# A change to a kernel

A Trainium2 kernel in raw Bass. Each change is traced through the code before it is run; then its result is given, and at the end why.

## The inputs

From the reference program:

~~~python
D_MODEL = 1024
BATCH = 1
SEQ = 1024
DEPTH = 2
SSM_WIDTH = D_MODEL // 2
SSM_GROUP = 16
SSM_GROUPS = SSM_WIDTH // SSM_GROUP
SSM_STATE = 64
DT_MIN = 1e-3
DT_MAX = 1e-1
N_HEADS = 8
QK_NOPE = 64
QK_ROPE = 32
QK_DIM = QK_NOPE + QK_ROPE
V_DIM = 64
Q_LORA = 256
KV_LORA = 128
ROPE_BASE = 10000.0
Q_BLOCK = 128
D_FF = -(-8 * D_MODEL // (3 * 256)) * 256
N_MOD = 6
EPS = 1e-6
IN_SIZES = (SSM_WIDTH, Q_LORA, KV_LORA, QK_ROPE, D_MODEL, D_MODEL)
IN_COLS = SSM_WIDTH + Q_LORA + KV_LORA + QK_ROPE + 2 * D_MODEL
kernel_name = "hybrid_s5_mla_adaln_trunk"
~~~

The reference program's inputs, by name, type and shape:

~~~text
x: float32 [1, 1024, 1024]
c: float32 [1, 1024]
positions: int32 [1, 1024]
w_ada: float32 [2, 1024, 6144]
b_ada: float32 [2, 6144]
norm1_g: float32 [2, 1024]
w_in: float32 [2, 1024, 2976]
ssm_a_re: float32 [2, 32, 64]
ssm_a_im: float32 [2, 32, 64]
ssm_log_dt: float32 [2, 32]
ssm_b_re: float32 [2, 32, 64, 16]
ssm_b_im: float32 [2, 32, 64, 16]
ssm_c_re: float32 [2, 32, 16, 64]
ssm_c_im: float32 [2, 32, 16, 64]
ssm_d: float32 [2, 512]
w_glu: float32 [2, 512, 512]
b_glu: float32 [2, 512]
w_a_out: float32 [2, 512, 1024]
q_norm_g: float32 [2, 256]
w_uq: float32 [2, 256, 768]
kv_norm_g: float32 [2, 128]
w_uk: float32 [2, 128, 512]
w_uv: float32 [2, 128, 512]
w_b_out: float32 [2, 512, 1024]
w_out: float32 [2, 1024, 1024]
norm2_g: float32 [2, 1024]
w_gate: float32 [2, 1024, 2816]
w_up: float32 [2, 1024, 2816]
w_down: float32 [2, 2816, 1024]
final_g: float32 [1024]
~~~

## The kernel

This version passes the check below. Parts that the changes do not touch are left out, as marked.

~~~python
from contextlib import ExitStack
import math
import numpy as np
import concourse.bass as bass
from concourse import mybir
from concourse.alu_op_type import AluOpType as ALU
ACT = mybir.ActivationFunctionType
F32 = mybir.dt.float32
F32R = mybir.dt.float32r
BF16 = mybir.dt.bfloat16
I32 = mybir.dt.int32
P = 128
# ... lines 13 to 26 left out
    def __init__(self, sem, per_layer, before=0):
        self.sem, self.per_layer, self.before = sem, per_layer, before
# ... lines 29 to 43 left out
def trunk(nc, x, c, positions, w_ada, b_ada, norm1_g, w_in, ssm_a_re, ssm_a_im, ssm_log_dt, ssm_b_re,
# ... lines 45 to 47 left out
    SEQ = x.shape[1]
# ... lines 49 to 59 left out
    CHUNKS = FT // 2
    SPLIT = (0, SSM, SSM + Q_LORA, SSM + Q_LORA + KV_LORA, SSM + Q_LORA + KV_LORA + QK_ROPE)
    assert (D, SEQ, SSM, G, N_STATE, M, Q_LORA, KV_LORA, HEADS) == (1024, 1024, 512, 32, 64, 16, 256, 128, 8)
    assert CH * M == P and FT % 2 == 0 and CHUNKS % 2 == 1
    U_U = 0
    U_GATE = 4
    U_CKV, U_CQ, U_KR = 20, 21, 23
    LATENTS = ((2,), (0, 1))
    LATENT_ORDER = (2, 0, 1)
    U_HEAD = 24
    U_GLU = 32
    U_MERGE = 34
    U_OUT = 42
    U_FFN = 50
    UNITS = U_FFN + 3 * FT
    assert UNITS % 2 == 0
    xs_dram = nc.dram_tensor("xs_scratch", (P, KT, SEQ), F32, kind="Internal").ap()
    gate_dram = nc.dram_tensor("gate_scratch", (2 * KT, P, SEQ), F32, kind="Internal").ap()
    u_dram = nc.dram_tensor("u_scratch", (P, G, CH, M), F32, kind="Internal").ap()
    ctx = ExitStack()
    with ctx:
        base = (nc.sbuf_base + 63) // 64 * 64
        where = [base]
        itemsize = {F32: 4, F32R: 4, BF16: 2, I32: 4}
        def sb(name, shape, dt=F32):
            size = itemsize[dt] * int(np.prod(shape[1:]))
            t = nc.alloc_sbuf_tensor_at(name, list(shape), dt, offset=where[0])
            where[0] += (size + 31) // 32 * 32
            assert where[0] <= nc.sbuf_usable_end, (name, where[0])
            return t
        ident = sb("ident", [P, P])
        ones_col = sb("ones_col", [P, 1])
        mean_col = sb("mean_col", [P, 1])
        eps_col = sb("eps_col", [P, 1])
        sgn = sb("sgn", [P, 1])
        nsgn = sb("nsgn", [P, 1])
        rope_sb = sb("rope_sb", [P, ROPE_ROWS])
        cols = sb("cols", [P, DEPTH, ROWS])
        pcol = sb("pcol", [P, ROWS])
        c_act = sb("c_act", [P, KT])
        mod = sb("mod", [P, 6, KT])
        a1 = sb("a1", [P, KT])
        a2 = sb("a2", [P, KT])
        std = sb("std", [P, 2, TT])
        rstd = sb("rstd", [P, 2, TT])
        neg_max = sb("neg_max", [P, 2])
        row_sum = sb("row_sum", [P, 2])
        row_inv = sb("row_inv", [P, 2])
        mask = sb("mask", [P, TT, SEQ], BF16)
        tq = sb("tq", [P, SEQ])
        tk = sb("tk", [P, SEQ])
        raw = sb("raw", [P, 2, 1024])
        whi = sb("whi", [P, 2, 1024], F32R)
        wlo = sb("wlo", [P, 2, 1024], F32R)
        b_st = sb("b_st", [P, G, M])
        b_sw = sb("b_sw", [P, G, M])
        c_raw = sb("c_raw", [P, 2, 4, P])
        a_raw = sb("a_raw", [G, 2, 2, N_STATE])
        d_raw = sb("d_raw", [G, CH, M])
        ldt = sb("ldt", [P, G])
        zero = where[0]
        K = 1024
        def place(kib):
            where[0] = zero + kib * K
        place(0)
        ada_raw = sb("ada_raw", [P, 2, 1024])
        ada_acc = sb("ada_acc", [P, 1024])
        place(12)
        latn_hi = sb("latn_hi", [P, 3, SEQ], F32R)
        k_hi = sb("k_hi", [P, 2, SEQ], F32R)
        place(128)
        latn_lo = sb("latn_lo", [P, 3, SEQ], F32R)
        k_lo = sb("k_lo", [P, 2, SEQ], F32R)
        place(32)
        h_hi = sb("h_hi", [P, KT, SEQ], F32R)
        h_lo = sb("h_lo", [P, KT, SEQ], F32R)
        x_sb = sb("x_sb", [P, KT, SEQ])
        place(96)
        uc = sb("uc", [P, G, CH, M])
        place(96)
# ... lines 140 to 146 stand in the diff
        place(128)
        gst = sb("gst", [P, 2, SEQ])
        t_ring = sb("t_ring", [P, 2, SEQ])
        rb = sb("rb", [P, SEQ])
        place(0)
        v_hi = sb("v_hi", [P, TT, P], F32R)
        v_lo = sb("v_lo", [P, TT, P], F32R)
        q_f = sb("q_f", [P, SEQ])
        place(32)
        q_hi = sb("q_hi", [P, 2, SEQ], F32R)
        q_lo = sb("q_lo", [P, 2, SEQ], F32R)
        probs = sb("probs", [P, 3, SEQ])
        pt_hi = sb("pt_hi", [P, 2, TT, 2 * P], F32R)
        pt_lo = sb("pt_lo", [P, 2, TT, 2 * P], F32R)
        pt_f = sb("pt_f", [P, 2, HALF])
        assert where[0] <= zero + 96 * K
        place(96)
        o_hi = sb("o_hi", [P, PAIRS, SEQ], F32R)
        o_lo = sb("o_lo", [P, PAIRS, SEQ], F32R)
        place(0)
        yc = sb("yc", [P, CH, SSM])
        be = sb("be", [P, 2, 4, CH, M])
        m_v2 = sb("m_v2", [P, 2, 4, CH, M])
        m_1 = sb("m_1", [P, 2, 4, CH, M])
        m_2 = sb("m_2", [P, 2, 4, CH, M])
        m_tmp = sb("m_tmp", [P, 2, 4, CH, M])
        mt_1 = sb("mt_1", [P, 2, 4, P])
        mt_2 = sb("mt_2", [P, 2, 4, P])
        toe = sb("toe", [P, 2, 4, P])
        toe_col = sb("toe_col", [P, 4, M])
        shift = sb("shift", [P, P + (CH - 1) * M])
        ub = sb("ub", [P, 2, 4, P])
        ut = sb("ut", [P, 2, 4, NC])
        rot_b = sb("rot_b", [P, 2, 4, NC])
        z_tmp = sb("z_tmp", [P, 3, 4, NC])
        g_sb = sb("g_sb", [P, 4, NC])
        pq = sb("pq", [P, 2, 4, NC + 1])
        powers = sb("powers", [P, 2, 3, G, 16])
        pw_s = sb("pw_s", [P, 2, G, CH + 1])
        pw_down = sb("pw_down", [P, 4, G, CH])
        assert where[0] <= zero + 96 * K
        place(128)
        c_st = sb("c_st", [P, G, M])
        c_sw = sb("c_sw", [P, G, M])
        c_n = sb("c_n", [P, G, M])
        bb = sb("bb", [P, G, M])
        bb_sw = sb("bb_sw", [P, G, M])
        d_t = sb("d_t", [P, G])
        a_t = sb("a_t", [P, 2, G])
        sm = sb("sm", [P, 20, G])
        trig = sb("trig", [P, 6, G])
        assert where[0] <= zero + 148 * K
        place(16)
        yt = sb("yt", [P, 4, SEQ])
        y_hi = sb("y_hi", [P, 4, SEQ], F32R)
        y_lo = sb("y_lo", [P, 4, SEQ], F32R)
        glu_s = sb("glu_s", [P, 2, SEQ])
        place(0)
        yg_hi = sb("yg_hi", [P, 4, SEQ], F32R)
        place(128)
        yg_lo = sb("yg_lo", [P, 4, SEQ], F32R)
        m_sum = sb("m_sum", [P, SEQ])
        place(16)
        gl = sb("gl", [P, 2, SEQ])
        m_ab = sb("m_ab", [P, 2, SEQ])
        mg_hi = sb("mg_hi", [P, KT, SEQ], F32R)
        mg_lo = sb("mg_lo", [P, KT, SEQ], F32R)
        place(0)
        hid_hi = sb("hid_hi", [P, 2, 2, SEQ], F32R)
        hid_lo = sb("hid_lo", [P, 2, 2, SEQ], F32R)
        place(128)
        silu = sb("silu", [P, 2, SEQ])
        place(32)
        x_in = sb("x_in", [P, TT, D])
        prow = sb("prow", [P, DEPTH, P])
        pos_i = sb("pos_i", [P, SEQ], I32)
        pos_f = sb("pos_f", [P, SEQ])
        posq_i = sb("posq_i", [P, TT], I32)
        posq_i2 = sb("posq_i2", [P, TT], I32)
        posq_f = sb("posq_f", [P, 2, TT])
# ... lines 227 to 231 left out
        place(12)
# ... lines 233 to 235 left out
        place(32)
# ... lines 237 to 242 left out
        def count(name, per_layer, before=0, credit=0):
# ... lines 244 to 250 left out
        w_lo_done = count("w_lo_done", UNITS, credit=1)
# ... lines 252 to 295 left out
        kr_done = count("kr_done", 3)
        kr_hi_done = count("kr_hi_done", 2)
        kr_ready = count("kr_ready", 2)
# ... lines 299 to 305 left out
        q_rot = count("q_rot", 2 * PAIRS)
        q_hi_done = count("q_hi_done", 2 * PAIRS)
# ... lines 308 to 362 left out
        def wait(eng, counter, l, n):
            eng.wait_ge(counter.sem, counter.at(l, n))
# ... lines 365 to 369 left out
        def unit_ready(eng, l, n, q=0):
            eng.wait_ge(w_lo_done.sem, w_lo_done.at(l, n + 1) + 2 * q)
# ... lines 372 to 380 left out
        PLAIN = [(lambda t: t, lambda t: t)]
        HEAD = head_pieces(None)
# ... lines 383 to 398 left out
        def split_lo(pool, l, n, q=0, pieces=PLAIN):
            s = n % 2
            pool.wait_ge(w_hi_done.sem, w_hi_done.at(l, n + 1) + 2 * q)
            for dst, src in pieces:
                last = pool.tensor_tensor(dst(wlo[:, s, :]), src(raw[:, s, :]), dst(whi[:, s, :].bitcast(F32)),
                                          ALU.subtract)
            last.then_inc(w_lo_done.sem, 1)
        def load_unit(sp, l, n, parts, q=0):
            s = n % 2
            sp.wait_ge(w_lo_done.sem, w_lo_done.at(l, max(n - 1, 0)) + 2 * q)
# ... lines 409 to 430 left out
        def _(sp):
# ... lines 432 to 457 left out
            with sp.Fori(0, DEPTH) as l:
# ... lines 459 to 503 left out
                with sp.Fori(0, PAIRS) as i:
                    for j in range(2):
                        uq = w_uq[l][:, bass.ds((2 * i + j) * QK_DIM, QK_DIM)].rearrange("(k p) n -> p k n", p=P)
                        pair_w = (w_uk, w_uv)[j][l][:, bass.ds(i * P, P)]
                        load_unit(sp, l, U_HEAD + j,
# ... lines 509 to 517 left out
                apart(sp)
                with sp.Fori(0, 4) as i:
                    for j in range(2):
                        sp.wait_ge(s5_pe.sem, s5_pe.at(l, j) + 2 * i)
                        src = u_dram[:, bass.ds((2 * i + j) * 4, 4)].rearrange("c g j m -> c g (j m)")
                        sp.dma_start(ub[:, j, :, :], src).then_inc(ub_loaded[j].sem, 16)
                apart(sp)
                with sp.Fori(0, 4) as i:
                    for j in range(2):
                        col = bass.ds((2 * i + j) * P, P)
                        dst = raw[:, j, :].rearrange("p (k n) -> p k n", k=8)
                        load_unit(sp, l, U_MERGE + j,
                                  [(dst[:, 0:4, :], w_a_out[l][:, col].rearrange("(k p) n -> p k n", p=P)),
                                   (dst[:, 4:8, :], w_b_out[l][:, col].rearrange("(k p) n -> p k n", p=P))], i)
                        if j == 0:
                            wait(sp, glu_mul, l, 4)
                            wait(sp, gst_spilled[0], l, 16 * KT)
                            wait(sp, gst_spilled[1], l, 16 * KT)
                        sp.wait_ge(mg_free.sem, mg_free.at(l, j) + 2 * i)
                        for side in range(2):
                            src = gate_dram[bass.ds(2 * i + (j + side * KT), 1)].rearrange("o p n -> (o p) n")
                            sp.dma_start(gl[:, side, :], src).then_inc(gl_loaded.sem, 16)
                apart(sp)
                with sp.Fori(0, 2) as i:
                    for j in range(4):
                        load_unit(sp, l, U_OUT + j, tile_unit(j, w_out[l], bass.ds((i * 4 + j) * P, P)), 2 * i)
                        if j == 1:
                            wait(sp, unit_used, l, U_OUT)
                        for k in ((), range(0, 4), (4, 5), (6, 7))[j]:
                            load_ada(1 - l, bass.ds(i * D, D), k, l, ada_used.at(l, 4 * KT + k - 1) + KT * i)
                def ffn_unit(n, w, col):
                    return tile_unit(n, w[l], col)
                def down_unit(n, rows, d):
                    src = w_down[l][rows, d * 4 * P:(d + 1) * 4 * P].rearrange("(k p) n -> k p n", p=P)
                    return [(raw[:, n % 2, k * 4 * P:(k + 1) * 4 * P], src[k]) for k in range(2)]
                for a in range(2):
                    for w_i, w in enumerate((w_gate, w_up)):
                        n = U_FFN + 2 * a + w_i
                        load_unit(sp, l, n, ffn_unit(n, w, slice(a * P, (a + 1) * P)))
                apart(sp)
                with sp.Fori(0, (CHUNKS - 1) // 2) as i:
                    for cc in range(2):
                        n = U_FFN + 4 + 6 * cc
                        for a in range(2):
                            for w_i, w in enumerate((w_gate, w_up)):
                                col = bass.ds((i * 4 + (2 + 2 * cc + a)) * P, P)
                                load_unit(sp, l, n + 2 * a + w_i, ffn_unit(n + 2 * a + w_i, w, col), 6 * i)
                        for d in range(2):
                            rows = bass.ds((i * 4 + 2 * cc) * P, 2 * P)
                            load_unit(sp, l, n + 4 + d, down_unit(n + 4 + d, rows, d), 6 * i)
                for d in range(2):
                    rows = slice((FT - 2) * P, FT * P)
                    load_unit(sp, l, UNITS - 2 + d, down_unit(d, rows, d))
            for t in range(TT):
                sp.wait_ge(fin_ev.sem, t + 1)
                sp.dma_start(out[0, t * P:(t + 1) * P, :], o_row[:, t % 2, :]).then_inc(out_done[t % 2].sem, 16)
            for s in out_done:
                sp.wait_ge(s.sem, 16 * (TT // 2))
        @block.gpsimd
        def _(pool):
            pool.memset(ident[:, :], 0.0).then_inc(pool_const.sem, 1)
            pool.wait_ge(pool_const.sem, 1)
            pool.affine_select(out=ident[:, :], in_=ident[:, :], compare_op=ALU.not_equal, fill=1.0, base=0,
                               pattern=[[-1, P]], channel_multiplier=1).then_inc(pool_const.sem, 1)
            def add_squares(l, occ, k):
                n = (KT - 1) * occ + k
                wait(pool, sq_ready, l, KT * occ + k + 1)
                if k > 1:
                    wait(pool, sq_added, l, n - 1)
                pool.tensor_tensor(sq_sum[:, :], t_ring[:, 0, :] if k == 1 else sq_sum[:, :], t_ring[:, k % 2, :],
                                   ALU.add).then_inc(sq_added.sem, 1)
            for k in range(1, KT):
                add_squares(0, 0, k)
            with pool.Fori(0, DEPTH) as l:
                for n in range(U_GATE):
                    split_lo(pool, l, n)
                apart(pool)
                with pool.Fori(0, 4) as i:
                    for j in range(4):
                        split_lo(pool, l, U_GATE + j, 2 * i)
# ... lines 598 to 605 stand in the diff
                            if last_pair:
                                split_lo(pool, l, U_GLU + tile // 3)
                            else:
                                split_lo(pool, l, U_HEAD + 2 + tile // 3, i, HEAD)
                        pool.wait_ge(pt_hi_done.sem, pt_hi_done.at(l, 2 * tile + 2) + 32 * i)
                        apart(pool)
                        at = (slice(None), tile // 2 % 2, slice(4, 8), slice((tile % 2) * P, (tile % 2 + 1) * P))
                        whole = pt_f[:, tile % 2, :].rearrange("p (k n) -> p k n", k=4)
                        pool.tensor_copy(pt_hi[at], whole).then_inc(pt_split.sem, 1)
                        pool.wait_ge(pt_split.sem, pt_split.at(l, tile + 1) + 16 * i)
                        pool.tensor_tensor(pt_lo[at], whole, pt_hi[at].bitcast(F32), ALU.subtract)\
                            .then_inc(pt_ready[1].sem, 1)
                apart(pool)
                with pool.Fori(0, PAIRS - 1) as i:
                    attention_pair(i, False)
                attention_pair(PAIRS - 1, True)
                wait(pool, s5_dve, l, S5_DVE_STEPS)
                apart(pool)
                with pool.Fori(0, 4) as i:
                    for j in range(2):
                        pool.wait_ge(toe_mm.sem, toe_mm.at(l, j - 1) + 2 * i)
                        grp = bass.ds((i * 2 + j) * 4, 4)
                        step = [9 * j]
                        def by_powers(v, powers):
                            return v[:, grp, powers].unsqueeze(3).broadcast_to([P, 4, CH, M])
                        def by_channels(v):
                            return v[:, grp, :].unsqueeze(2).broadcast_to([P, 4, CH, M])
                        def combine(dst, p_a, v_a, p_b, v_b, powers, op):
                            pool.wait_ge(mat_step.sem, mat_step.at(l, step[0]) + 18 * i)
                            pool.tensor_tensor(m_tmp[:, 0], by_powers(p_a, powers), by_channels(v_a), ALU.mult)\
                                .then_inc(mat_step.sem, 1)
                            pool.tensor_tensor(m_tmp[:, 1], by_powers(p_b, powers), by_channels(v_b), ALU.mult)\
                                .then_inc(mat_step.sem, 1)
                            pool.wait_ge(mat_step.sem, mat_step.at(l, step[0] + 2) + 18 * i)
                            pool.tensor_tensor(dst, m_tmp[:, 0], m_tmp[:, 1], op).then_inc(mat_step.sem, 1)
                            step[0] += 3
                        down = slice(0, CH)
                        re, im, nre, sim = (pw_down[:, t] for t in range(4))
                        combine(be[:, j, :, :, :], re, bb, sim, bb_sw, down, ALU.add)
                        combine(m_v2[:, j], nre, bb_sw, im, bb, down, ALU.add)
                        up = slice(1, CH + 1)
                        (re, im), (nre, sim) = ((t[:, 0], t[:, 1]) for t in (abar_powers, pw_s))
                        pool.wait_ge(s5_pe.sem, s5_pe.at(l, j) + 2 * i)
                        combine(m_1[:, j], nre, c_st, im, c_sw, up, ALU.subtract)
                apart(pool)
                with pool.Fori(0, 4) as i:
                    for j in range(2):
                        split_lo(pool, l, U_MERGE + j, i)
                split_lo(pool, l, U_OUT)
                split_lo(pool, l, U_OUT + 1)
                for n in range(KT):
                    split_lo(pool, l, U_OUT + n + 2)
                    if n:
                        add_squares(l, 1, n)
                apart(pool)
                with pool.Fori(0, CHUNKS - 1) as i:
                    for j in range(6):
                        split_lo(pool, l, U_FFN + 2 + j, 3 * i)
                for n in range(UNITS - 4, UNITS):
                    split_lo(pool, l, n)
                for k in range(1, KT):
                    add_squares(l, 2, k)
        @block.tensor
        def _(pe):
            pe.wait_ge(pool_const.sem, 2)
            pe.wait_ge(const_loaded.sem, 16 * CONSTS)
            for d in range(DEPTH):
                last = pe.transpose(ps[:, 0, d * P:d * P + ROWS], prow[0:ROWS, d, :], ident[0:ROWS, 0:ROWS])
            last.then_inc(cols_mm.sem, 1)
            pe.wait_ge(x_in_loaded.sem, 16 * TT)
            for k in range(KT):
                b = 2 + 2 * (k % 2)
                if k >= 2:
                    pe.wait_ge((xt_act, xt_dve)[k % 2].sem, k // 2)
                for t in range(TT):
                    last = pe.transpose(ps[:, b + t // 4, (t % 4) * P:(t % 4 + 1) * P],
                                        x_in[:, t, k * P:(k + 1) * P], ident[:, 0:P])
                last.then_inc(xt_mm.sem, 1)
            def mod_products():
                for n in range(KT):
# ... lines 686 to 704 left out
            with pe.Fori(0, DEPTH) as l:
# ... lines 706 to 765 left out
                even, odd = U_HEAD % 2, 1 - U_HEAD % 2
# ... lines 767 to 772 left out
                def even_queries(i, ahead):
                    unit_ready(pe, l, U_HEAD + 2 * ahead, i)
# ... lines 775 to 784 left out
                def attention_pair(i, last_pair):
                    def scores(g):
                        head = g // 8
# ... lines 788 to 791 left out
                        for t in range(2):
                            kk = slice(t * HALF, (t + 1) * HALF)
                            first = pe.matmul(ps[:, b + t, :], q_hi[:, head, q], k_hi[:, head, kk], start=True, stop=False)
                            if t == 0 and g in (0, 3):
                                first.then_inc(unit_used.sem, 1)
                            pe.matmul(ps[:, b + t, :], q_hi[:, head, q], k_lo[:, head, kk], start=False, stop=False)
                            last = pe.matmul(ps[:, b + t, :], q_lo[:, head, q], k_hi[:, head, kk], start=False, stop=True)
# ... lines 799 to 826 left out
                    def values():
                        unit_ready(pe, l, U_HEAD + 1, i)
# ... lines 829 to 867 left out
                wait(pe, kr_ready, l, 2)
# ... lines 869 to 1042 left out
        def _(act):
# ... lines 1044 to 1074 left out
            with act.Fori(0, DEPTH) as l:
# ... lines 1076 to 1121 left out
                split_hi(act, l, U_CKV + 4, 0, HEAD)
# ... lines 1123 to 1129 left out
                split_hi(act, l, U_HEAD + 1, 0, HEAD)
                wait(act, kr_done, l, 3)
                for head in range(2):
                    copy(k_hi[64:P, head, :], kr_t[64:P, 0, :]).then_inc(kr_hi_done.sem, 1)
                def even_queries_and_keys(i, ahead):
# ... lines 1135 to 1137 left out
                    for head in range(2):
                        copy(k_hi[0:64, head, :], pair(2, 64 * head, 64 * head + 64)).then_inc(k_hi_done.sem, 1)
                def attention_pair(i, last_pair):
# ... lines 1141 to 1146 left out
                    for g in range(18):
# ... lines 1148 to 1177 left out
                        if g in (1, 4):
                            if last_pair:
                                split_hi(act, l, U_GLU + g // 4)
                            else:
                                split_hi(act, l, U_HEAD + 2 + g // 4, i, HEAD)
# ... lines 1183 to 1290 left out
        def _(dve):
            def lo_of(out, value, hi):
                return dve.tensor_tensor(out, value, hi.bitcast(F32), ALU.subtract)
# ... lines 1294 to 1304 left out
            def ada_product(l, n, k, at_q=0):
# ... lines 1306 to 1310 left out
                else:
                    last = dve.scalar_tensor_tensor(ada_acc[:, :], ada_raw[:, s, :], c_act[:, k:k + 1], ada_acc[:, :],
                                                    ALU.mult, ALU.add)
                last.then_inc(ada_used.sem, 1)
            def modulation(l, n, at_q, dst, bias):
                dve.wait_ge(mod_mm.sem, mod_mm.at(l, n + 1) + at_q)
                apart(dve)
                dve.tensor_tensor(dst, ps[:, 7, 0:KT], bias, ALU.add).then_inc(mod_ready.sem, 1)
# ... lines 1319 to 1327 left out
            def reduce_angle(counted, src, tmp, dst):
                counted(dve.tensor_scalar(tmp, src, 1.0 / (2 * math.pi), ROUND, ALU.mult, ALU.add))
                counted(dve.tensor_scalar(tmp, tmp, ROUND, None, ALU.subtract))
                for part in TWO_PI_PARTS:
                    counted(dve.scalar_tensor_tensor(dst, tmp, -part, src, ALU.mult, ALU.add))
# ... lines 1333 to 1347 left out
            for m in range(2):
                for k in range(KT):
                    ada_product(-1, 4 * KT + m * KT + k, k)
                    if m == 0 and k % 2:
                        dve.wait_ge(xt_mm.sem, k + 1)
                        dve.tensor_copy(x_sb[:, k, :], pair(4)).then_inc(xt_dve.sem, 1)
                    if k % 2 == 0:
                        t = (m * KT + k) // 2
                        link(dve.tensor_scalar(mask_t[:, :], pos_f[:, :], posq_f[:, 0, t:t + 1], 65536.0,
                                               ALU.subtract, ALU.mult))
                        link(dve.scalar_tensor_tensor(mask_t[:, :], pos_lo[:, :], posq_f[:, 1, t:t + 1], mask_t[:, :],
                                                      ALU.subtract, ALU.add))
                        link(dve.tensor_scalar(mask[:, t, :], mask_t[:, :], 0.0, MASKED, ALU.is_gt, ALU.mult))
                modulation(-1, 4 + m, 0, mod[:, m, :], cols[:, 0, ROW_B_ADA + m * KT:ROW_B_ADA + (m + 1) * KT])
            dve.wait_ge(mod_ready.sem, 2)
            dve.scalar_tensor_tensor(a1[:, :], mod[:, 1, :], 1.0, cols[:, 0, ROW_N1:ROW_N1 + KT], ALU.add, ALU.mult)\
                .then_inc(a1_ready.sem, 1)
            dve.wait_ge(act_const.sem, 3)
            link(dve.tensor_tensor(ang_k[:, :], ang_k[:, :], ang_k[:, :], ALU.mult))
            link(dve.tensor_scalar(ang_k[:, :], ang_k[:, :], -2.0, 1.0, ALU.mult, ALU.add))
            link(dve.tensor_scalar(tq[:, :], ang_k[:, :], rope_sb[:, 1:2], rope_sb[:, 3:4], ALU.mult, ALU.add))
            link(dve.scalar_tensor_tensor(tq[:, :], sin_t[:, :], rope_sb[:, 2:3], tq[:, :], ALU.mult, ALU.add))
            link(dve.tensor_scalar(tk[:, :], ang_k[:, :], rope_sb[:, 4:5], None, ALU.mult))
            link(dve.scalar_tensor_tensor(tk[:, :], sin_t[:, :], rope_sb[:, 5:6], tk[:, :], ALU.mult, ALU.add))
            def norm(l, occ, gain):
                wait(dve, std_ready, l, occ + 1)
                dve.reciprocal(rstd[:, 0, :], std[:, 0, :]).then_inc(rstd_ready.sem, 1)
                wait(dve, rb_ready, l, occ + 1)
                def scaled(k):
                    if k >= 2:
                        wait(dve, h_ready, l, KT * occ + k - 1)
                    dve.scalar_tensor_tensor(t_ring[:, k % 2, :], x_sb[:, k, :], gain[:, k:k + 1], rb[:, :],
                                             ALU.mult, ALU.mult).then_inc(t_ready.sem, 1)
                scaled(0)
                for k in range(KT):
                    if k + 1 < KT:
                        scaled(k + 1)
                    wait(dve, h_hi_done, l, KT * occ + k + 1)
                    dve.scalar_tensor_tensor(h_lo[:, k, :], t_ring[:, k % 2, :], mod[:, 3 * occ, k:k + 1],
                                             h_hi[:, k, :].bitcast(F32), ALU.add, ALU.subtract).then_inc(h_ready.sem, 1)
            with dve.Fori(0, DEPTH) as l:
                dve.tensor_copy(pcol[:, :], cols[:, bass.ds(l, 1), :].rearrange("p o r -> p (o r)")).then_inc(pcol_ready.sem, 1)
                wait(dve, a1_ready, l, 0)
                wait(dve, pcol_ready, l, 1)
                norm(l, 0, a1)
                wait(dve, x_spilled, l, 16)
                for j in range(4, CH):
                    if j < CH - 1:
                        wait(dve, u_mm, l, j + 1)
                    else:
                        wait(dve, unit_used, l, U_GATE)
                    dve.tensor_copy(uc[:, :, j, :], ps[:, j, :].rearrange("p (g m) -> p g m", m=M)).then_inc(u_ev_dve.sem, 1)
                apart(dve)
                with dve.Fori(0, 4) as i:
                    for k in range(KT):
                        ada_product(l, k, k, KT * i)
                    modulation(l, 0, i, mod[:, bass.ds(i + 2, 1), :].rearrange("p o k -> p (o k)"),
                               pcol[:, bass.ds((i + 2) * KT, KT)])
                wait(dve, mod_ready, l, 4)
                dve.scalar_tensor_tensor(a2[:, :], mod[:, 4, :], 1.0, pcol[:, ROW_N2:ROW_N2 + KT], ALU.add, ALU.mult)\
                    .then_inc(a2_ready.sem, 1)
                for s in range(2):
                    wait(dve, gst_spilled[s], l, 16 * KT)
                def latent_rms(side):
                    wait(dve, lat_std, l, side + 1)
                    dve.reciprocal(rstd[:, side, :], std[:, side, :]).then_inc(lat_rstd.sem, 1)
                def latent(n):
                    a, side = LATENT_ORDER[n], (n + 1) // 2
                    wait(dve, lat_rb_ready, l, side + 1)
                    dve.scalar_tensor_tensor(lat[:, a, :], lat[:, a, :], pcol[:, ROW_QN + a:ROW_QN + a + 1],
                                             lat_rb[:, side, :], ALU.mult, ALU.mult).then_inc(lat_t.sem, 1)
                def latent_lo(n):
                    a = LATENT_ORDER[n]
                    wait(dve, lat_hi_done, l, n + 1)
                    lo_of(latn_lo[:, a, :], lat[:, a, :], latn_hi[:, a, :]).then_inc(lat_ready.sem, 1)
                latent_rms(0)
                latent(0)
                latent_rms(1)
                latent_lo(0)
                latent(1)
                latent(2)
                latent_lo(1)
                latent_lo(2)
# ... lines 1431 to 1441 stand in the diff
                def queries_lo(i, head, ahead=0):
                    dve.wait_ge(q_hi_done.sem, q_hi_done.at(l, 2 * ahead + head + 1) + 2 * i)
                    lo_of(q_lo[:, head, :], q_f[:, :], q_hi[:, head, :]).then_inc(q_ready.sem, 1)
                def keys_lo(i, ahead=0):
                    for head in range(2):
                        dve.wait_ge(k_hi_done.sem, k_hi_done.at(l, 2 * ahead + head + 1) + 2 * i)
                        lo_of(k_lo[0:64, head, :], pair(2, 64 * head, 64 * head + 64), k_hi[0:64, head, :])\
                            .then_inc(k_ready.sem, 1)
                def attention_pair(i, last_pair):
                    def head_output(m):
                        rows = slice(64 * (m // 2), 64 * (m // 2) + 64)
                        cols_ = slice((m % 2) * HALF, (m % 2 + 1) * HALF)
                        dve.wait_ge(o_hi_done.sem, o_hi_done.at(l, m + 1) + 4 * i)
                        lo_of(o_lo[rows, bass.ds(i, 1), cols_].rearrange("p o n -> p (o n)"), ps[rows, 6 + m % 2, :],
                              o_hi[rows, bass.ds(i, 1), cols_].rearrange("p o n -> p (o n)")).then_inc(o_ready.sem, 1)
                    for g in range(18):
                        if 1 <= g <= 16:
                            r = g - 1
                            dve.wait_ge(p_exp.sem, p_exp.at(l, r + 1) + 16 * i)
                            if r >= 2:
                                dve.wait_ge(p_ready.sem, p_ready.at(l, r - 1) + 16 * i)
                            dve.reciprocal(row_inv[:, r % 2:r % 2 + 1], row_sum[:, r % 2:r % 2 + 1]).then_inc(p_inv.sem, 1)
                        if g >= 2:
                            tile = g - 2
                            dve.wait_ge(pt_hi_done.sem, pt_hi_done.at(l, 2 * tile + 1) + 32 * i)
                            at = (slice(None), tile // 2 % 2, slice(0, 4), slice((tile % 2) * P, (tile % 2 + 1) * P))
                            lo_of(pt_lo[at], ps[:, 4, :].rearrange("p (k n) -> p k n", k=4), pt_hi[at])\
                                .then_inc(pt_ready[0].sem, 1)
                        if g < 16:
                            dve.wait_ge(s_mm.sem, s_mm.at(l, g + 1) + 16 * i)
                            apart(dve)
                            s = pair(2 * (g % 2))
                            dve.tensor_tensor_reduce(out=s, in0=s, in1=mask[:, g % TT, :], scale=1.0, scalar=3e38,
                                                     op0=ALU.add, op1=ALU.min, accum_out=neg_max[:, g % 2:g % 2 + 1])\
                                .then_inc(s_max.sem, 1)
                        if g == 0:
                            for t in range(2):
                                dve.wait_ge(v_hi_done.sem, v_hi_done.at(l, t + 1) + 2 * i)
                                lo_of(v_lo[:, 4 * t:4 * t + 4, :], ps[:, 4 + t, :].rearrange("p (k n) -> p k n", k=4),
                                      v_hi[:, 4 * t:4 * t + 4, :]).then_inc(v_ready.sem, 1)
                        if g == 2:
                            queries(i, 1)
                            queries_lo(i, 1)
                        if g == 17 and not last_pair:
                            queries(i, 0, 1)
                        if g >= 8 and g % 4 == 0:
                            head_output((g - 8) // 4)
                    if not last_pair:
                        queries_lo(i, 0, 1)
                        keys_lo(i, 1)
                    head_output(3)
                queries(0, 0)
                queries_lo(0, 0)
                keys_lo(0)
                apart(dve)
                with dve.Fori(0, PAIRS - 1) as i:
                    attention_pair(i, False)
                attention_pair(PAIRS - 1, True)
                n_s5 = [0]
                def s5(inst, linked=True):
                    inst.then_inc(s5_dve.sem, 1)
                    n_s5[0] += 1
                    if linked:
                        wait(dve, s5_dve, l, n_s5[0])
                wait(dve, s5_loaded, l, 16 * 14)
                wait(dve, s5_pe, l, 1)
                s5(dve.tensor_copy(a_t[:, :, :], ps[:, 0, 0:2 * G].rearrange("p (i g) -> p i g", i=2)), False)
                s5(dve.tensor_copy(d_t[:, :], ps[:, 0, 2 * G:3 * G]), False)
                s5(dve.tensor_copy(c_st[:, :, :], ps[:, 1, :].rearrange("p (g m) -> p g m", m=M)), False)
                s5(dve.tensor_copy(c_sw[:, :, :], ps[:, 2, :].rearrange("p (g m) -> p g m", m=M)))
                ar, ai = a_t[:, 0, :], a_t[:, 1, :]
                v = [sm[:, t, :] for t in range(S_SCI + 1)]
                wait(dve, s5_act, l, 1)
                s5(dve.tensor_tensor(v[S_AD], ar, v[S_DT], ALU.mult))
                s5(dve.tensor_scalar(v[S_AD8], v[S_AD], float(CH), None, ALU.mult))
                assert n_s5[0] == S5_EXP_READY
                s5(dve.tensor_tensor(v[0], ai, v[S_DT], ALU.mult))
                for a, factor in ((0, None), (2, float(CH)), (4, 16.0)):
                    if factor:
                        s5(dve.tensor_scalar(v[a], v[a - 2], factor, None, ALU.mult))
# ... lines 1522 to 1528 left out
                s5(dve.tensor_scalar(cosines, cosines, -2.0, 1.0, ALU.mult, ALU.add))
# ... lines 1530 to 1538 left out
                while m < 16:
# ... lines 1540 to 1544 left out
                    for part, (x_a, x_b), op in ((0, (0, 1), ALU.subtract), (1, (1, 0), ALU.add)):
# ... lines 1546 to 1558 left out
                s5(dve.tensor_scalar(v[S_NR], pw_re[:, :, 1], 1.0, None, ALU.subtract), False)
                s5(dve.tensor_tensor(v[S_T1], ar, ar, ALU.mult), False)
                s5(dve.tensor_tensor(v[S_T2], ai, ai, ALU.mult))
                s5(dve.tensor_tensor(v[S_T1], v[S_T1], v[S_T2], ALU.add))
                s5(dve.reciprocal(v[S_DEN], v[S_T1]))
                for dst, x_a, x_b, op in ((v[S_CR], v[S_NR], pw_im[:, :, 1], ALU.add),
                                          (v[S_CI], pw_im[:, :, 1], v[S_NR], ALU.subtract)):
# ... lines 1566 to 1571 left out
                for dst, x_a, x_b, op in ((bb, b_st, b_sw, ALU.add), (bb_sw, b_sw, b_st, ALU.subtract)):
# ... lines 1573 to 1580 left out
                with dve.Fori(0, 4) as i:
                    for j in range(2):
# ... lines 1583 to 1597 left out
                        for side, (x_a, x_b), op in ((0, (0, 1), ALU.subtract), (1, (1, 0), ALU.add)):
# ... lines 1599 to 1608 left out
                        rot(dve.tensor_tensor(m_2[:, j, :, :, :], by_step(t0), by_step(t1), ALU.subtract))
# ... lines 1610 to 1613 left out
                        rot(dve.tensor_tensor(t2, t0, t1, ALU.add))
                        for g in range(4):
                            rot(dve.tensor_tensor_scan(out=g_sb[:, g, :],
                                                       data0=sm[:, S_MAG8, bass.ds(first_group + g, 1)].broadcast_to([P, NC]),
                                                       data1=z_tmp[:, 2, g, :], initial=0.0, op0=ALU.mult, op1=ALU.add),
                                g == 3)
                        dve.wait_ge(toe_mm.sem, toe_mm.at(l, j + 1) + 2 * i)
                        for g in range(4):
                            last = dve.scalar_tensor_tensor(
                                toe[:, j, g, :].rearrange("p (j m) -> p j m", m=M),
                                ident[:, 0:P].rearrange("p (j m) -> p j m", m=M), d_t[:, bass.ds(first_group + g, 1)],
                                ps[:, 2, :].rearrange("p (j g m) -> p g j m", g=4, m=M)[:, g], ALU.mult, ALU.add)
# ... lines 1626 to 1630 left out
                for q in range(4):
                    wait(dve, y_hi_done, l, q + 1)
                    lo_of(y_lo[:, q, :], yt[:, q, :], y_hi[:, q, :]).then_inc(y_ready.sem, 1)
                for n in range(4):
# ... lines 1635 to 1637 left out
                    lo_of(yg_lo[:, n, :], glu_s[:, n % 2, :], yg_hi[:, n, :]).then_inc(yg_ready.sem, 1)
                apart(dve)
                with dve.Fori(0, 4) as i:
                    for j in range(2):
# ... lines 1642 to 1647 left out
                        dve.tensor_tensor(m_sum[:, :], m_ab[:, 0, :], m_ab[:, 1, :], ALU.add).then_inc(mg_step.sem, 1)
                        dve.wait_ge(mg_hi_done.sem, mg_hi_done.at(l, j + 1) + 2 * i)
                        tile = bass.ds(2 * i + j, 1)
                        lo_of(mg_lo[:, tile, :].rearrange("p o n -> p (o n)"), m_sum[:, :],
# ... lines 1652 to 1654 left out
                with dve.Fori(0, 2) as i:
                    for j in range(4):
# ... lines 1657 to 1659 left out
                        dve.scalar_tensor_tensor(x_tile, pair(2 * (j % 2)), mod[:, 2, tile], x_tile, ALU.mult, ALU.add)\
# ... lines 1661 to 1667 left out
                dve.scalar_tensor_tensor(a1[:, :], mod[:, 1, :], 1.0,
                                         cols[:, bass.ds(1 - l, 1), ROW_N1:ROW_N1 + KT].rearrange("p o k -> p (o k)"),
                                         ALU.add, ALU.mult).then_inc(a1_ready.sem, 1)
                wait(dve, a2_ready, l, 1)
                norm(l, 1, a2)
                def up_part(n, q, c_static, c_reg, buf):
                    for a in range(2):
# ... lines 1675 to 1678 left out
                        lo_of(hid_lo[:, buf, a, :], silu[:, a, :], hid_hi[:, buf, a, :]).then_inc(hid_ready.sem, 1)
                def down_part(n, q, c_static, c_reg):
                    for t in range(KT):
# ... lines 1682 to 1686 left out
                        dve.scalar_tensor_tensor(x_sb[:, t, :], pair(2 * (t % 2)), mod[:, 5, t:t + 1], x_sb[:, t, :],
                                                 ALU.mult, ALU.add).then_inc(dn_ev.sem, 1)
# ... lines 1689 to 1717 left out
~~~

## The check

Each version is built for the chip and then run in the instruction-level simulator with its race detector on. The run must end, and the outputs must be finite and agree with the reference within bounds. A version can fail by a data race, a semaphore race, a deadlock, NaN or inf, wrong values, a read of memory that it has not written, or a refusal by the build. The simulator fills memory that was never written with NaN and refuses most reads of bytes that still belong to an earlier tile. The race detector takes semaphore waits and drains, with what follows from them, as order. Queue order serves between TensorE's matmuls and transposes, except in the row-tile case below; on another engine it does not order a compute instruction's write after an earlier compute instruction's read, whatever the distance. It also counts as data races, when nothing orders them, two engines on one PSUM bank and 32-partition quadrant, reads included; two matmuls from different row tiles of one tiling mode into one bank and quadrant; and two Pool instructions in which different Q7 cores both read or both write the same 16 partitions, the cores being counted from each operand's start partition. A wait on an engine's compute instruction covers its earlier compute instructions. Most reads of SBUF or PSUM bytes last written under another tensor's name are refused, padding included.

## Change 1, to the kernel above

~~~diff
--- before.py
+++ after.py
@@ -140,7 +140,7 @@
         lat = sb("lat", [P, 3, SEQ])
         lat_sq = sb("lat_sq", [P, 3, SEQ])
         lat_rb = sb("lat_rb", [P, 2, SEQ])
-        place(32)
+        place(108)
         kr_t = sb("kr_t", [P, 2, SEQ])
         place(128)
         sq_sum = sb("sq_sum", [P, SEQ])
@@ -598,8 +598,18 @@
                 for n in (U_CKV, U_CQ, U_CQ + 1):
                     split_lo(pool, l, n)
                 split_lo(pool, l, U_KR, 0, KR)
-                for j in range(2):
-                    split_lo(pool, l, U_HEAD + j, 0, HEAD)
+                split_lo(pool, l, U_HEAD, 0, HEAD)
+                wait(pool, w_lo_done, l, U_HEAD + 1)
+                wait(pool, kr_done, l, 2)
+                pool.tensor_tensor(kr_t[64:P, 0, :], kr_t[64:P, 0, :], kr_t[64:P, 1, :], ALU.add).then_inc(kr_done.sem, 1)
+                wait(pool, kr_done, l, 3)
+                split_lo(pool, l, U_HEAD + 1, 0, HEAD)
+                wait(pool, w_lo_done, l, U_HEAD + 2)
+                for head in range(2):
+                    wait(pool, kr_hi_done, l, head + 1)
+                    pool.tensor_tensor(k_lo[64:P, head, :], kr_t[64:P, 0, :], k_hi[64:P, head, :].bitcast(F32),
+                                       ALU.subtract).then_inc(kr_ready.sem, 1)
+                wait(pool, kr_ready, l, 2)
                 def attention_pair(i, last_pair):
                     for tile in range(16):
                         if tile in (0, 3):
@@ -1431,11 +1441,6 @@
                 wait(dve, unit_used, l, U_KR + 1)
                 dve.tensor_tensor(kr_t[64:P, 0, :], pair(6, 0, 64), tk[0:64, :], ALU.mult).then_inc(kr_done.sem, 1)
                 dve.tensor_tensor(kr_t[64:P, 1, :], pair(6, 64, P), tk[64:P, :], ALU.mult).then_inc(kr_done.sem, 1)
-                wait(dve, kr_done, l, 2)
-                dve.tensor_tensor(kr_t[64:P, 0, :], kr_t[64:P, 0, :], kr_t[64:P, 1, :], ALU.add).then_inc(kr_done.sem, 1)
-                for head in range(2):
-                    wait(dve, kr_hi_done, l, head + 1)
-                    lo_of(k_lo[64:P, head, :], kr_t[64:P, 0, :], k_hi[64:P, head, :]).then_inc(kr_ready.sem, 1)
                 def queries(i, head, ahead=0):
                     dve.wait_ge(q_mm.sem, q_mm.at(l, 2 * ahead + head + 1) + 2 * i)
                     dve.tensor_tensor(q_f[:, :], pair(6 * head), tq[:, :], ALU.mult).then_inc(q_rot.sem, 1)
~~~

### Trace

1. The hunks.
 - Hunk 1 moves `kr_t` from KiB 32 to KiB 108 above `zero`.
 - Hunk 2 splits Pool's loop over `U_HEAD + j`, inserts the sum of the two `kr_t` halves (third `kr_done`) and the two `k_lo[64:P]` subtractions (`kr_ready`), with waits on `w_lo_done`, `kr_done`, `kr_hi_done`, `kr_ready`.
 - Hunk 3 removes the sum and both subtractions from Vector, with its waits on `kr_done` 2 and `kr_hi_done` 1 and 2.

2. Address of `kr_t`. Its size is 2 x 1024 x 4 = 8 KiB per partition, so it fills KiB 108 to 116. `lat` takes 96 to 108, `lat_sq` 108 to 120, `lat_rb` 120 to 128. It therefore lies on `lat_sq` tiles 0 and 1, and misses `lat`, which Vector still rewrites and reads. Other tenants are `uc` (96 to 112), `x_sb` (96 to 128), `o_hi` (96 to 112, so tile 3 is hit) and `o_lo` (112 to 128, so tile 0 is hit). `place(128)` follows at once, so no later address shifts.

3. Can Vector's writes `kr_t[64:P, 0, :]` and `kr_t[64:P, 1, :]` meet a live `lat_sq`? Tiles 0 and 1 belong to side 1 of `LATENTS`. Vector runs `latent_rms(1)` first, with `wait(dve, lat_std, l, side + 1)`, that is 2. That standard deviation comes out of the sum over these squares, so the squares were written and read by then. The producing lines are left out, but the value cannot exist otherwise. `uc` and the spilled `x_sb` shared these bytes with `lat` and `lat_sq` already, and were released before those were written. No live reader is left.

4. Can the attention outputs overwrite `kr_t` early? `o_lo` tile 0 is written in pair 0 by `head_output`, after `o_hi_done`; `o_hi` tile 3 is written in pair 3. Both follow products of probabilities, hence scores. TensorE has `wait(pe, kr_ready, l, 2)` ahead of the attention, and `kr_ready` 2 is Pool's last subtraction. A wait on it covers Pool's earlier sum, and Pool had waited for `kr_hi_done` 2, so ScalarE's `copy(k_hi[64:P, ...], kr_t[64:P, 0, :])` reads are finished too. Vector gets this through `s_mm` before any `head_output`. Ordered by semaphores.

5. Why the address had to move: at KiB 32 the buffer coincided with `q_hi` (32 to 40), which ScalarE writes after `q_rot`. Vector's `queries(0, 0)` no longer comes after the `kr_t` reads. At 108 `q_hi` does not touch it, so the lost program order does not matter there. `q_f` sits at 8 to 12 and is not involved.

6. Semaphore values, layer 0 (per-layer totals 3, 2, 2). Vector's two products give `kr_done` 1 and 2; Pool waits 2, adds, gives 3. ScalarE waits 3, copies head 0 and head 1, giving `kr_hi_done` 1 and 2. Pool waits each in turn and gives `kr_ready` 1 and 2. Could a wait be met by other increments? The third `kr_done` comes only after the wait for the first two, and layer 1's first one from Vector comes after Vector waited on products behind `kr_ready`. Layer 1 repeats with 5, 6; 4; 4. The totals agree.

7. Is there a cycle? Pool performs `split_lo` of 24 first, then `wait(pool, w_lo_done, l, U_HEAD + 1)`. `unit_ready` for unit n uses `at(l, n + 1)`, so this names unit 24, just issued: Pool waits for its own finished work. Then `kr_done` 2 needs Vector, which needs `unit_used` at `U_KR + 1`, that is unit 23 consumed; its low half was issued before. Could TensorE need unit 25 before consuming 23? Unit 25 shares slot 1 with unit 23 (`s = n % 2`), so 25 follows 23. ScalarE's `split_hi` of 25 precedes its `wait(act, kr_done, l, 3)`; it needs the raw load of 25, and `load_unit` asks only for `at(l, 24)`, unit 23's low half. Pool's `kr_done` 3 stands before its `split_lo` of 25, so ScalarE does not depend on that split. Pool's `kr_hi_done` waits then need ScalarE's copies, which need `kr_done` 3, already given. After that Pool proceeds to tile 0. TensorE needs 25's low half first in `values()`, and Pool issues it before the `kr_hi_done` waits. The chain runs forward.

8. Q7 cores. With operands starting at partition 64 the check counts core 0 on 64 to 79, whereas a full-height split puts core 4 there. The Trainium skill's GPSIMD page says consecutive Pool instructions are no barrier between cores and asks for a completion wait. Boundaries:
 - split 24 to sum: `w_lo_done` at `U_HEAD + 1`, covering the KR and latent splits too.
 - sum to split 25: `wait(pool, kr_done, l, 3)`.
 - split 25 to subtractions: `w_lo_done` at `U_HEAD + 2`.
 - subtraction 0 to 1: the same start and the same cores.
 - subtractions to attention splits: `wait(pool, kr_ready, l, 2)`.
 All five are covered.

9. Does `k_lo[64:P]`, KiB 140 to 148, have earlier occupants that Pool does not know about? `t_ring` tile 1 (140 to 144) and `rb` (144 to 148) were read by Vector in `norm`, which finished earlier on Vector's queue, and `kr_done` 2 covers that. ScalarE's reads of `t_ring` ended before `h_hi_done`, which Vector awaited. The previous layer's TensorE reads of `k_lo` lie far behind through Vector's waits. `k_lo[0:64]`, written by Vector in `keys_lo`, is on other partitions. No new overlap.

10. Operands. The Pool instructions have SBUF inputs and outputs only, 64 partitions from 64, dims [64, 1024] on both sides; F32R output with a bitcast F32 input is the shape `split_lo` uses. PSUM is still read by Vector alone, in `pair(6, 0, 64)` and `pair(6, 64, P)`. The arithmetic is the same: sum, then `kr_t` minus `k_hi`. Both `kr_t` halves are written under that name in rows 64 to 127 before Pool reads them, and `k_hi[64:P]` before each subtraction by `kr_hi_done`.

11. Removed Vector waits: did anyone lean on Vector having seen `kr_hi_done`? Vector's later writes to shared bytes are `o_lo` and later tenants, covered in step 4. Reuse of banks 6 and 7 depends on Vector's PSUM reads, which precede `kr_done` 2 and therefore `kr_ready`, and are also covered by any later Vector increment such as `q_rot`. TensorE's own guard lines are left out; no read of those banks was moved.

12. Weighing. The riskiest new access is Pool's in-place sum and its later reads of `kr_t` at KiB 108 to 116, between `lat_sq` and the attention outputs. `latent_rms(1)` waiting on `lat_std` closes the front, and `wait(pe, kr_ready, l, 2)` closes the back. The Q7 core hazard is closed by the four own-queue waits. What stays uncertain lies in the left-out lines of TensorE and ScalarE. The forecast is a pass.

Verdict before the run: it passes the check (chance of passing: 87 in 100).

### Result

The version passed the check.

## Why change 1 passed

A near version failed with a data race:

~~~text
RaceCondition: Single-core race (core 0)
WRITE(q_hi_100) without proper synchronization with prior op READ(kr_t_92) which is Activation instruction #115, but this WRITE is only synchronized with Activation instructions through #109.
Prior Instruction I-7268 : ACT Activation out=[dt.float32r@k_hi_82_set+132096:[[2048, 64], [1, 1024]]] in=[dt.float32@kr_t_92_set+131072:[[2048, 64], [1, 1024]], 0, 1, 0] func=ActivationFunctionType.Copy  update:S[kr_hi_done]++1
[cut]
~~~

From that version to this one:

~~~diff
--- before.py
+++ after.py
@@ -141,5 +141,5 @@
         lat_sq = sb("lat_sq", [P, 3, SEQ])
         lat_rb = sb("lat_rb", [P, 2, SEQ])
-        place(32)
+        place(108)
         kr_t = sb("kr_t", [P, 2, SEQ])
         place(128)
~~~

The place most likely to break is the storage of `kr_t`. Each of `kr_t` and `q_hi` takes 2 x 1024 x 4 bytes, 8 KiB, so at `place(32)` both fill KiB 32 to 40.

In the starting kernel Vector ran `wait(dve, kr_hi_done, l, head + 1)` for both heads before `queries(0, 0)`. Anything waiting on its `q_rot` increment therefore came after ScalarE's two `copy(k_hi[64:P, head, :], kr_t[64:P, 0, :])` reads. The change moves those waits to Pool and this cover is gone.

The near version kept `place(32)`. Its message pairs a write to `q_hi` with the read of `kr_t` by Activation #115, the copy that increments `kr_hi_done`, and finds order only through #109. The writer is not named; the `q_hi_done` waits make ScalarE likely. If so, the deciding rule is the check's: off TensorE, queue order does not order a compute instruction's write after an earlier compute instruction's read.

`place(108)` puts `kr_t` at KiB 108 to 116, clear of `q_hi`. In front, `latent_rms(1)` waits `lat_std`, which follows the squares of tiles 0 and 1 of `lat_sq`. Behind, `wait(pe, kr_ready, l, 2)` holds the scores, and so `o_hi` and `o_lo`, until every reader of `kr_t` is done. Pool's own waits separate operands starting at partition 64 from full-height ones, as the check's rule on Q7 cores requires.

The trace in hindsight. The forecast was right. Step 5 decided it: with `kr_t` at 32 to 40, `q_hi` would no longer come after the `kr_t` reads, which is the pair the near message names. Steps 3 and 4 closed the new place. The layouts of steps 2, 5 and 9 and the counts of steps 6 and 7 recount as stated. Steps 3, 5 and 11 rested partly on left-out lines: the writers of `lat_sq`, ScalarE's write of `q_hi`, and TensorE's bank guards. The pass settles those doubts for the simulator; a chip was not run.

To carry over. When work and its waits move from one engine to another, list the buffers sharing the bytes that those waits protected, and check that a semaphore still orders the next tenant's first write after the old reads, or that the address has moved to a place so guarded.
